# A change to a kernel

A Trainium2 kernel in Tile. Each change is traced through the code before it is run; then its result is given, and at the end why.

## The inputs

From the reference program:

~~~python
D_MODEL = 2048
BATCH = 1
SEQ = 256
DEPTH = 2
CHUNK = 64
Q_BLOCK = 128
N_MIXERS = 2
CONV_WIDTH = 31
N_HEADS = 16
QK_NOPE_DIM = 128
QK_ROPE_DIM = 64
V_HEAD_DIM = 128
Q_LORA_RANK = 512
KV_LORA_RANK = 512
D_FF = 4 * D_MODEL
ROPE_THETA = 10000.0
NORM_EPS = 1e-6
LN_EPS = 1e-5
N_CONV_LAYERS = (DEPTH + 1) // 2
N_MLA_LAYERS = DEPTH // 2
kernel_name = "hybrid_conformer_conv_mla_sqrelu_trunk"
_drawn_inputs = setup_inputs
def setup_inputs(seed: int = 0) -> dict:
    key = jax.random.key(seed)
    ks = iter(jax.random.split(key, 32))
    f32 = jnp.float32
    def dense(shape, fan_in):
        return jax.random.normal(next(ks), shape, f32) * (fan_in ** -0.5)
    def gain(shape):
        return 1.0 + 0.02 * jax.random.normal(next(ks), shape, f32)
    def bias(shape):
        return 0.02 * jax.random.normal(next(ks), shape, f32)
    Nc, Nm, D = N_CONV_LAYERS, N_MLA_LAYERS, D_MODEL
    x = jax.random.normal(next(ks), (BATCH, SEQ, D), f32)
    positions = jnp.broadcast_to(jnp.arange(SEQ, dtype=jnp.int32)[None, :], (BATCH, SEQ))
    return {
        "x": x,
        "positions": positions,
        "norm_mixer_g": gain((DEPTH, D)),
        "norm_mlp_g": gain((DEPTH, D)),
        "conv_w_pw1": dense((Nc, D, 2 * D), D),
        "conv_b_pw1": bias((Nc, 2 * D)),
        "conv_w_dw": dense((Nc, CONV_WIDTH, D), CONV_WIDTH),
        "conv_b_dw": bias((Nc, D)),
        "conv_ln_g": gain((Nc, D)),
        "conv_ln_b": bias((Nc, D)),
        "conv_w_pw2": dense((Nc, D, D), D),
        "conv_b_pw2": bias((Nc, D)),
        "mla_w_in": dense((Nm, D, Q_LORA_RANK + KV_LORA_RANK + QK_ROPE_DIM), D),
        "mla_q_norm_g": gain((Nm, Q_LORA_RANK)),
        "mla_kv_norm_g": gain((Nm, KV_LORA_RANK)),
        "mla_w_q_up": dense((Nm, Q_LORA_RANK, N_HEADS * (QK_NOPE_DIM + QK_ROPE_DIM)), Q_LORA_RANK),
        "mla_w_kv_up": dense((Nm, KV_LORA_RANK, N_HEADS * (QK_NOPE_DIM + V_HEAD_DIM)), KV_LORA_RANK),
        "mla_w_o": dense((Nm, N_HEADS * V_HEAD_DIM, D), N_HEADS * V_HEAD_DIM),
        "mlp_w1": dense((DEPTH, D, D_FF), D),
        "mlp_w2": dense((DEPTH, D_FF, D), D_FF),
        "final_norm_g": gain((D,)),
    }
def setup_inputs(seed=0):
    import zlib
    import numpy as np
    out = dict(_drawn_inputs(seed))
    spreads = {}
    factors = {'norm_mixer_g': 4.019,
     'conv_b_pw1': 4.105,
     'conv_ln_g': 3.94,
     'conv_ln_b': 4.626,
     'conv_b_pw2': 2.671,
     'mla_q_norm_g': 8.0,
     'mla_kv_norm_g': 8.0,
     'final_norm_g': 2.905}
    for name, (base, spread) in spreads.items():
        noise = np.random.default_rng([zlib.crc32(name.encode()), seed]).standard_normal(out[name].shape)
        drawn = base * np.exp(spread * noise) if base else spread * noise
        out[name] = __import__('jax').numpy.asarray(drawn.astype(out[name].dtype))
    for name, factor in factors.items():
        out[name] = (out[name] * factor).astype(out[name].dtype)
    return out
~~~

## The kernel

This version passes the check below. Parts that the changes do not touch are left out, as marked.

~~~python
import math
from contextlib import ExitStack
from fractions import Fraction
import concourse.bass as bass
import concourse.tile as tile
from concourse import mybir
from concourse._compat import with_exitstack
from concourse.masks import make_identity
F32 = mybir.dt.float32
F32R = mybir.dt.float32r
BF16 = mybir.dt.bfloat16
I32 = mybir.dt.int32
AF = mybir.ActivationFunctionType
ALU = mybir.AluOpType
AX = mybir.AxisListType
P = 128
D = 2048
KC = D // P
T = 2
S = T * P
FF = 4 * D
NB = 512
NNB = D // NB
W = 31
PAD = W - 1
H = 16
DN = 128
DR = 64
DV = 128
QR = 512
KR = 512
CHUNK = 64
PARTS = 4
PAD_CONST = 24
PAD_SMALL = 32
PAD_RIGHT = 48
PAD_KV = 8
PAD_O = 56
WB = 6
LOOK = WB // 2 - 1
LAST_PE = 22
SIDE = 2
LAST_SIDE = (3, 6, 4)
JOIN = 14
LEAD = 7
LOOK_UP = 5
REST = (16, 18, 22)
LAST_REST = (20, 17, 0)
FILL_AT = (5, 15)
MIX_ONE, MIX_FIRST, MIX_SECOND = (0, 2, 2, 1, 1, 2, 2, 2), (0, 2, 2, 1, 1, 2, 1, 1, 2), (2, 2, 1, 1, 2, 1, 1, 2)
N_S, N_G = 8, 4
SEVENS = tuple(((2, 3, 4, 5, 6, 7),) * 3 + (last,) for last in ((0, 2, 4), (0, 2)))
MADE = tuple(((0, 2, 1, 3, 4, 5, 6, 7),) * 3 + (last,) for last in ((0, 1, 2, 3, 5, 4, 6, 7), range(8)))
LATE_G = ((5, 6, 7), (4, 5, 6, 7))
N_WARM = 14
N_WARM_LN = (8, 26, 14)
EPS = 1e-6
LN_EPS = 1e-5
SCALE = (DN + DR) ** -0.5
NEG = -1.0e30
TWO_PI = 2.0 * math.pi
def two_pi_parts(n, bits=6):
    rest = Fraction("6.283185307179586476925286766559005768394338798750")
    parts, lsb = [], Fraction(1, 8)
    for _ in range(n):
        q = (rest // lsb) * lsb
        parts.append(float(q))
        rest -= q
        lsb /= 1 << bits
    return parts
PI_PARTS = two_pi_parts(9)
# ... lines 72 to 98 left out
):
    nc = tc.nc
    PSUM = bass.MemoryType.PSUM
    const = ctx.enter_context(tc.tile_pool(name="const", bufs=1))
    main = ctx.enter_context(tc.tile_pool(name="main", bufs=1))
    wpool = ctx.enter_context(tc.tile_pool(name="wpool", bufs=2))
    small = ctx.enter_context(tc.tile_pool(name="small", bufs=2))
    psum, psum_cx = {}, [ExitStack()]
    def repool(name, **banks):
        psum_cx[0].close()
        psum_cx[0] = ExitStack()
        psum.clear()
        for kind, n in banks.items():
            psum[kind] = psum_cx[0].enter_context(tc.tile_pool(name=kind + name, bufs=n, space=PSUM, reuse_waits="tile"))
    ctx.callback(lambda: psum_cx[0].close())
    const.tile([P, PAD_CONST], F32, name="pad_const")
    small.tile([P, PAD_SMALL], F32, tag="pad_small", name="pad_small", bufs=1)
    edge = ctx.enter_context(tc.tile_pool(name="edge", bufs=1, side="right"))
    pad_right = edge.tile([P, PAD_RIGHT], F32, name="pad_right")
    nc.gpsimd.memset(pad_right, 0.0)
    uid = [0]
    def nm(s):
        uid[0] += 1
        return f"{s}_{uid[0]}"
    def acc_tile():
        return psum["acc"].tile([P, NB], F32, tag="acc", name=nm("acc"))
    def tr_tile():
        return psum["tr"].tile([P, NB], F32, tag="tr", name=nm("tr")) if "tr" in psum else acc_tile()
    def load(srcs, nj, pool=None):
        shape = [P, nj, sum(src.shape[-1] for src in srcs)]
        if pool is None:
            raw = wpool.tile(shape, F32, tag="raw", name=nm("raw"), bufs=3)
        else:
            raw = pool.tile(shape, F32, tag="more", name=nm("raw"), bufs=1)
        at = 0
        for src in srcs:
            nc.sync.dma_start(raw[:, :, at : at + src.shape[-1]], src)
            at += src.shape[-1]
        return raw
    def split_half(raw, h, eng):
        _, nj, cols = raw.shape
        js = slice(h * nj // 2, (h + 1) * nj // 2)
        hi = wpool.tile([P, nj // 2, cols], F32R, tag="hi", name=nm("hi"), bufs=WB)
        lo = wpool.tile([P, nj // 2, cols], F32R, tag="lo", name=nm("lo"), bufs=WB)
        nc.scalar.activation(hi, raw[:, js, :], AF.Copy)
        eng.tensor_tensor(lo, raw[:, js, :], hi.bitcast(F32), op=ALU.subtract)
        return hi, lo
    def split(raw, eng):
        half = raw.shape[1] // 2
        parts = [split_half(raw, h, eng) for h in range(2)]
        def at_j(j):
            hi, lo = parts[j // half]
            return hi[:, j % half, :], lo[:, j % half, :]
        return at_j
    def load_split(srcs, nj):
        return split(load(srcs, nj), nc.vector)
    def rows(w, k0, nk, c0, n):
        return w[k0 * P : (k0 + nk) * P, c0 : c0 + n].rearrange(
            "(j p) n -> p j n", p=P
        )
    def mm3(ps, sh, sl, mh, ml, start, stop):
        nc.tensor.matmul(ps, sh, mh, start=start, stop=False)
        nc.tensor.matmul(ps, sl, mh, start=False, stop=False)
        nc.tensor.matmul(ps, sh, ml, start=False, stop=stop)
    def hi_part(ps, hi, scale=1.0):
        nc.scalar.activation(hi, ps, AF.Copy, scale=scale)
    def lo_part(ps, hi, lo, scale=None):
        if scale is None:
            nc.vector.tensor_tensor(lo, ps, hi.bitcast(F32), op=ALU.subtract)
        else:
            nc.vector.scalar_tensor_tensor(
                out=lo, in0=ps, scalar=scale, in1=hi.bitcast(F32), op0=ALU.mult, op1=ALU.subtract
            )
    def rsqrt(ms, n, eps, name):
        v = small.tile([P, n], F32, tag=f"v{name}", name=nm("v"))
        y = small.tile([P, n], F32, tag=f"y{name}", name=nm("y"))
        t = small.tile([P, n], F32, tag=f"t{name}", name=nm("t"))
        nc.vector.tensor_scalar(v, ms, scalar1=eps, scalar2=None, op0=ALU.add)
        nc.scalar.activation(t, v, AF.Sqrt)
        nc.vector.reciprocal(y, t)
        nc.vector.scalar_tensor_tensor(out=t, in0=y, scalar=-0.5, in1=y, op0=ALU.mult, op1=ALU.mult)
        nc.vector.tensor_tensor(t, t, v, op=ALU.mult)
        nc.vector.scalar_tensor_tensor(out=y, in0=t, scalar=1.5, in1=y, op0=ALU.add, op1=ALU.mult)
        return y
    def warm(fn):
        w = small.tile([P, 1], F32, tag="warm", name=nm("warm"))
        nc.scalar.activation(w, ident[:, 0:1], fn)
    def keep_warm(src, n):
        pt = acc_tile()
        for i in range(n):
            nc.tensor.transpose(pt[:, i % 4 * P : (i % 4 + 1) * P], src, ident)
    def rms_rstd(ssq, n_parts, dim, name):
        ms = small.tile([P, T], F32, tag=f"ms{name}", name=nm("ms"))
        if n_parts > 1:
            nc.vector.tensor_reduce(ms, ssq, axis=AX.X, op=ALU.add)
            nc.vector.tensor_scalar(ms, ms, scalar1=1.0 / dim, scalar2=None, op0=ALU.mult)
        else:
            nc.vector.tensor_scalar(ms, ssq[:, :, 0], scalar1=1.0 / dim, scalar2=None, op0=ALU.mult)
        return rsqrt(ms, T, EPS, name)
# ... lines 198 to 212 left out
    xs = main.tile([P, T, D], F32, name="xs")
# ... lines 214 to 221 left out
    ident = const.tile([P, P], F32, name="ident")
    make_identity(nc, ident)
    def stage_rows(pool, srcs, queue):
        stage = pool.tile([P, P], F32, tag="stage", name=nm("stage"), bufs=6)
        at = 0
        for v, r in srcs:
            queue.dma_start(stage[at : at + r, :], v.rearrange("a (c p) -> (a c) p", p=P))
            at += r
        return stage
    def turn(dst, stage):
        n = dst.shape[-1]
        pt = tr_tile()
        nc.tensor.transpose(pt[:, :n], stage[:n, :], ident[:n, :n])
        nc.vector.tensor_copy(dst, pt[:, :n])
    n_vecs, n_vecs2 = (sum(r for _, r in v) for v in (vec_rows, vec_rows2))
    vecs = const.tile([P, n_vecs], F32, name="vecs")
    vecs2 = const.tile([P, n_vecs2], F32, name="vecs2")
# ... lines 239 to 243 left out
    def right_pool(name, bufs):
        xt_cx[0].close()
        xt_cx[0] = ExitStack()
        return xt_cx[0].enter_context(tc.tile_pool(name=name, bufs=bufs, side="right", reuse_waits="tile"))
    ctx.callback(lambda: xt_cx[0].close())
    def open_xt(name):
        pool = right_pool(name, 1)
        xt[:] = [
            pool.tile([P, KC // NNB, 2 * S], F32R, name=nm("xt")) for _ in range(NNB)
        ]
    xhl = lambda k: xt[k // 4][:, k % 4, :]
    xh = lambda k: xhl(k)[:, :S]
    xl = lambda k: xhl(k)[:, S:]
    open_xt("xt0")
    scratch = main.tile([P, NB], F32, name="scratch")
    xh_kt = lambda k, t: xh(k)[:, t * P : (t + 1) * P]
    xl_kt = lambda k, t: xl(k)[:, t * P : (t + 1) * P]
    def residual_stage(last, gain, r_scale=None):
        ssq = small.tile([P, T, NNB], F32, tag="ssq", name=nm("ssq")) if last else None
        def add(n, ps, t):
            sl = slice(n * NB, (n + 1) * NB)
            if r_scale is None:
                nc.vector.tensor_tensor(xs[:, t, sl], ps[t], xs[:, t, sl], op=ALU.add)
            else:
                nc.vector.scalar_tensor_tensor(
                    out=xs[:, t, sl], in0=ps[t], scalar=r_scale[:, t : t + 1], in1=xs[:, t, sl],
                    op0=ALU.mult, op1=ALU.add,
                )
        def prepare(n, only=None):
            sl = slice(n * NB, (n + 1) * NB)
            if last:
                if gain is not None:
                    for j in range(2):
                        to_T(xs, 4 * n + 2 * j, xh, xl, gain)
                for t in range(T) if only is None else [only]:
                    nc.scalar.activation(scratch, xs[:, t, sl], AF.Square, accum_out=ssq[:, t, n : n + 1])
        return ssq, add, prepare
    def product_A(w, k_lo, nk, hi, lo, add, prepare, blocks=range(NNB), due=(), finish=None, before=None):
# ... lines 282 to 286 left out
            def products(u, t):
                for j in range(4):
                    k = 4 * u + j
                    mm3(ps[t], hi(k, t), lo(k, t), *wjs[u](j), k == 0, k == nk - 1)
# ... lines 291 to 314 left out
    NPAIR = FF // P // PARTS // 2
    A11, A22, A12, S3, S1, S2, S4 = range(7)
    class Unit:
        def __init__(self, src, nj, chunks):
            self.src, self.nj, self.chunks = src, nj, chunks
    class Chunk:
        def __init__(self, prep, run, after=(), now=None):
            self.prep, self.run, self.after, self.now, self.tight = prep, run, after, now, False
    def hi_lo(n):
        return [wpool.tile([P, n, NB], F32R, tag=c, name=nm(c), bufs=WB) for c in ("hi", "lo")]
    def split_into(parts, src):
        nc.scalar.activation(parts[0], src, AF.Copy)
        nc.vector.tensor_tensor(parts[1], src, parts[0].bitcast(F32), op=ALU.subtract)
    def stream(chunks, todo, pool):
        units = list(dict.fromkeys(unit for unit, _ in chunks))
        raws, parts, late, homes = {}, {}, [], {}
        def start(home):
            if len(raws) < len(units):
                unit = units[len(raws)]
                homes[unit] = home
                raws[unit] = load([unit.src], unit.nj, home)
        done = [0]
        def prep():
            n = done[0]
            if n == len(chunks):
                return
            done[0] += 1
            unit, c = chunks[n]
            held = late[:]
            late.clear()
            more = unit.chunks[c].prep(raws[unit], parts.setdefault(unit, {}))
            if more is not None:
                late.append(more)
            for fn in held:
                fn()
            if c == unit.last_read:
                start(homes[unit])
        for home in (None, None, None, pool):
            start(home)
        for n, (unit, c) in enumerate(chunks):
            chunk = unit.chunks[c]
            while done[0] < min(n + (LOOK_UP if chunk.tight else WB), len(chunks)):
                if todo:
                    todo.pop(0)()
                prep()
            if done[0] == len(chunks):
                while late:
                    late.pop(0)()
                for fn in todo[: 2 if n < len(chunks) - 1 else None]:
                    todo.remove(fn)
                    fn()
            chunk.run(parts[unit])
            if chunk.now is not None:
                chunk.now()
            todo += chunk.after
        while todo:
            todo.pop(0)()
    def mlp(layer, ssq, next_gain, finish=None, before=None, last_w1=None):
        w1, w2 = mlp_w1[layer], mlp_w2[layer]
        r2 = small.tile([P, T], F32, tag="r2", name=nm("r2"))
        made_stage, pre, first_tiles = [], [], {}
        def u_tile():
            return first_tiles.pop("u", None) or mp.tile([P, 2, 2 * S], F32, tag="U", name=nm("U"), bufs=2)
        def f_tile():
            return first_tiles.pop("f", None) or mp.tile([P, 8, P], F32, tag="W", name=nm("W"), bufs=1)
        def up_units(hs, q, p, extra):
            sevens = SEVENS[layer][q]
            held = {}
            def up_unit(b):
                ps = []
                def chunk(h):
                    def prep(raw, parts):
                        parts[h] = [a.rearrange("p a (j n) -> p (a j) n", n=P) for a in hi_lo(2)]
                        split_into(parts[h], raw[:, 8 * h : 8 * h + 8, :])
                    def run(parts):
                        if not ps:
                            ps.append(acc_tile())
                        wh, wl = parts.pop(h)
                        for j in range(8):
                            k = 8 * h + j
                            nc.tensor.matmul(ps[0], wh[:, j, :], xhl(k), start=k == 0, stop=False)
                            nc.tensor.matmul(ps[0][:, :S], wl[:, j, :], xh(k), start=False, stop=k == KC - 1)
                    def out():
                        if b == 0:
                            held["u"] = u_tile()
                        nc.scalar.activation(held["u"][:, b, :], ps[0], AF.Copy)
                    if h == 0:
                        return Chunk(prep, run)
                    return Chunk(prep, run, [add, square, forms, part] + extra if b == 1 else [], now=out)
                unit = Unit(rows(w1, 0, KC, ((q * NPAIR + p) * 2 + b) * P, P), KC, [chunk(h) for h in range(2)])
                unit.last_read = 1
                return unit
            def add():
                v = held["u"][:, :, :S]
                nc.vector.tensor_tensor(v, v, held["u"][:, :, S:], op=ALU.add)
            def square():
                v = held["u"][:, :, :S]
                nc.scalar.activation(v, v, AF.Relu)
                if p in sevens:
                    held["f"] = f = f_tile()
                    nc.scalar.activation(f[:, 0:4, :].rearrange("p (b t) n -> p b (t n)", b=2), v, AF.Square)
                    held["src"], shape, tag, n = f[:, 1:8, :], [P, 7, P], "s", N_S
                else:
                    nc.scalar.activation(v, v, AF.Square)
                    held["src"], shape = v, [P, 2, S]
                    tag, n = ("s", N_S) if q == PARTS - 1 and p in LATE_G[layer] else ("g", N_G)
                held["hl"] = [mp.tile(shape, F32R, tag=tag + c, name=nm(tag + c), bufs=n) for c in "hl"]
            def forms():
                if p in sevens:
                    f = held["f"]
                    nc.vector.tensor_tensor(
                        f[:, 4:6, :], f[:, 0:1, :].broadcast_to([P, 2, P]), f[:, 1:3, :], op=ALU.subtract
                    )
                    nc.vector.tensor_tensor(f[:, 6, :], f[:, 1, :], f[:, 5, :], op=ALU.subtract)
                    nc.vector.tensor_tensor(f[:, 7, :], f[:, 3, :], f[:, 6, :], op=ALU.subtract)
            def part():
                hs[p] = held["hl"]
                split_into(hs[p], held["src"])
            return [up_unit(b) for b in range(2)]
        def down_units(hs, q, n2, held, final):
# ... lines 435 to 446 left out
            def xs_add(n, src, t):
                sl = slice(n * NB, (n + 1) * NB)
                nc.vector.scalar_tensor_tensor(
                    out=xs[:, t, sl], in0=src, scalar=r2[:, t : t + 1], in1=xs[:, t, sl], op0=ALU.mult, op1=ALU.add
                )
            def mm(name, sh, sl, mh, ml, stop):
                if name not in banks:
                    banks[name] = acc_tile()
                mm3(banks[name], sh, sl, mh, ml, name not in seen, stop)
                seen.add(name)
            def plain(p, k, part, n, t):
                gh, gl = (a[:, k, t * P : (t + 1) * P] for a in hs[p])
                bs = n - na
                mm(outs[t, n], gh, gl, part[0][:, bs, :], part[1][:, bs, :], (final or (t, n) == (0, na)) and p == last_plain and k == 1)
            def early():
                while todo:
                    todo.pop(0)()
                s1, s5 = (a[:, i, :] for a in [u_tile()] for i in range(2))
                uv = mp.tile([P, 2, NB], F32, tag="W", name=nm("W"), bufs=1)
                u, v = uv[:, 0, :], uv[:, 1, :]
                def first():
                    nc.scalar.activation(s1, banks["P1"], AF.Copy)
                    nc.scalar.activation(s5, banks["Q5"], AF.Copy)
                    nc.vector.tensor_tensor(u, s1, banks["Q6"], op=ALU.subtract)
                    nc.vector.tensor_tensor(v, u, banks["Q7"], op=ALU.subtract)
                def second():
                    xs_add(nb, s1, 1)
                    xs_add(nb, v, 0)
                def third():
                    nc.vector.tensor_tensor(u, s5, u, op=ALU.subtract)
                    nc.vector.tensor_tensor(v, s5, v, op=ALU.subtract)
                def fourth():
                    xs_add(na, u, 1)
                    xs_add(na, v, 0)
                return [first, second, third, fourth]
            def end():
                if not final:
                    xs_add(na, banks.pop("Q0"), 0)
                    seen.remove("Q0")
                    return
                for t, n in ((0, nb), (1, nb), (1, na), (0, na)):
                    xs_add(n, banks[outs[t, n]], t)
                if last:
                    pre.extend((prepare, n) for n in (na, nb))
            def finale():
                before(nssq)
                for t in range(T):
                    for n in (nb, na):
                        for p, parts in kept:
                            for k in range(2):
                                plain(p, k, parts[k], n, t)
                        xs_add(n, banks[outs[t, n]], t)
                        prepare(n, t)
                    finish(nssq, t)
            def next_prepare():
                if pre:
                    fn, n = pre.pop(0)
                    fn(n)
            def plain_unit(p):
                def chunk(k):
                    def prep(raw, parts):
                        parts[k] = hi_lo(2)
                        split_into(parts[k], raw[:, k, :].rearrange("p (b n) -> p b n", b=2))
                    def run(parts):
                        if tail and p >= NPAIR - 3:
                            if k == 0:
                                kept.append((p, parts))
                            if p == last_plain and k == 1:
                                finale()
                            return
                        for t in range(T):
                            for n in (na, nb):
                                plain(p, k, parts[k], n, t)
                    after = []
                    if p == NPAIR - 2 and last and n2 == NNB // 2 - 1:
                        after = [next_prepare]
                    if k == 1 and p == last_plain and not tail:
                        return Chunk(prep, run, now=end)
                    return Chunk(prep, run, after)
                return [chunk(k) for k in range(2)], 1
            def seven_unit(p):
                x, tt = [], []
                gh_gl = lambda f: (a[:, f, :] for a in hs[p])
                def run(names):
                    def fn(parts):
                        for name, f, key, i in names:
                            part = parts[key]
                            mm(name, *gh_gl(f), part[0][:, i, :], part[1][:, i, :],
                               final and p == last_seven and name in ("P1", "Q5", "Q6", "Q7"))
                    return fn
                def one(raw, parts):
                    x.append(raw.rearrange("p j (b n) -> p (j b) n", b=2))
                    tt.append(mp.tile([P, 2, NB], F32, tag="T", name=nm("T"), bufs=1))
                    parts["one"] = hi_lo(1)
                    nc.vector.tensor_tensor(
                        tt[0], x[0][:, 0:1, :].broadcast_to([P, 2, NB]), x[0][:, 1:3, :], op=ALU.add
                    )
                    split_into(parts["one"], x[0][:, 1:2, :])
                def two(raw, parts):
                    parts["two"] = hi_lo(2)
                    split_into(parts["two"], x[0][:, 2:4, :])
                def t13(raw, parts):
                    parts["t13"] = hi_lo(2)
                    split_into(parts["t13"], tt[0])
                    for i in range(2):
                        nc.vector.tensor_tensor(tt[0][:, i, :], tt[0][:, 0, :], x[0][:, 2 + i, :], op=ALU.add)
                def t24(raw, parts):
                    parts["t24"] = hi_lo(2)
                    return lambda: split_into(parts["t24"], tt[0])
                return [
                    Chunk(one, run([("P1", A11, "one", 0)])),
                    Chunk(two, run([("Q3", S4, "two", 0), ("P2", A12, "two", 1)])),
                    Chunk(t13, run([("Q5", S1, "t13", 0), ("Q7", S3, "t13", 1)])),
                    Chunk(
                        t24, run([("Q6", S2, "t24", 0), ("P4", A22, "t24", 1)]),
                        now=todo_early if final and p == last_seven else None,
                    ),
                ], 2
            def todo_early():
                first, *others = early()
                first()
                todo[:0] = others
            made = []
            for p in range(NPAIR):
                chunks, last_read = seven_unit(p) if p in sevens else plain_unit(p)
                unit = Unit(rows(w2, 2 * (q * NPAIR + p), 2, na * NB, 2 * NB), 2, chunks)
                unit.last_read = last_read
                made.append(unit)
            return made
        with ExitStack() as cx:
            mp = cx.enter_context(tc.tile_pool(name=f"mp{layer}", bufs=1, reuse_waits="tile"))
            todo, chunks = [], []
            def norm():
                r = rms_rstd(ssq, NNB, D, "n")
                nc.vector.tensor_tensor(r2, r, r, op=ALU.mult)
            def put(unit, cs=None):
                chunks.extend((unit, c) for c in (range(len(unit.chunks)) if cs is None else cs))
            def ups(hs, q):
                end = norm if q == 0 else last_w1 if q == PARTS - 1 else None
                return [
                    unit for p in MADE[layer][q]
                    for unit in up_units(hs, q, p, [end] if p == MADE[layer][q][-1] and end is not None else [])
                ]
            hs, run, begun = {}, ({}, set()), False
            for unit in ups(hs, 0):
                put(unit)
            for q in range(PARTS):
                now, hs = hs, {}
                more = ups(hs, q + 1) if q < PARTS - 1 else []
                for n2 in ((0, 1) if q % 2 else (1, 0)):
                    final = q == PARTS - 1 or n2 == 1 - q % 2
                    units = down_units(now, q, n2, run, final)
                    order = SEVENS[layer][q]
                    plain = [p for p in range(NPAIR) if p not in order]
# ... lines 601 to 618 left out
                    if final:
                        run = ({}, set())
            with tc.manual_schedule():
                first_tiles.update(u=u_tile(), f=f_tile())
                stream(chunks, todo, mp)
            return made_stage[0][0], [lambda fn=fn, n=n: fn(n) for fn, n in pre]
    with ExitStack() as cx:
        cv = cx.enter_context(tc.tile_pool(name="cv", bufs=1, reuse_waits="tile"))
        cv2 = cx.enter_context(tc.tile_pool(name="cv2", bufs=2, reuse_waits="tile"))
# ... lines 628 to 631 left out
        NW = W * KC // 4
        w_dw = cv.tile([P, W * KC], F32, name="w_dw")
        vecs_rows = stage_rows(cv, vec_rows, nc.scalar)
        xn = cv.tile([P, T, D], F32, tag="tok", name="xn")
        b2 = cv.tile([P, D], F32, name="b2")
        cn = cv.tile([P, T, D], F32, tag="tok", name="cn")
        sh = cv.tile([P, KC, S], F32R, name="sh")
        sl_ = cv.tile([P, KC, S], F32R, name="sl_")
        stats = cv.tile([P, T, KC // 2, 6], F32, name="stats")
        UC = 2
        NU = UC * KC
        raws, wjs = {}, {}
        def conv_load(n):
            if n < NU:
                c, k = n // UC, n % UC * 8
                raws[n] = load(
                    [rows(conv_w_pw1[0], k, 8, c * P, P), rows(conv_w_pw1[0], k, 8, D + c * P, P)], 8
                )
            elif n < NU + KC // 2:
                raws[n] = load([rows(conv_w_pw2[0], 2 * (n - NU), 2, 0, 2 * NB)], 2)
        def conv_half(n, h):
            if n < NU + KC // 2:
                wjs[n, h] = split_half(raws[n], h, nc.gpsimd if 0 < n + h and (n, h) < (NU + 1, 1) else nc.vector)
        def conv_split(n):
            conv_half(n, 0)
            conv_half(n, 1)
        def conv_w(n, j):
            half = raws[n].shape[1] // 2
            hi, lo = wjs[n, j // half]
            return hi[:, j % half, :], lo[:, j % half, :]
        def conv_mm(c, k0, nk=4):
            for k in range(k0, k0 + nk):
                wh, wl = conv_w(UC * c + k // 8, k % 8)
                for b in range(2):
                    bs = slice(b * P, (b + 1) * P)
                    o = pss[c][b][:, :S]
                    nc.tensor.matmul(o, wh[:, bs], xh(k), start=k == 0, stop=False)
                    nc.tensor.matmul(o, wh[:, bs], xl(k), start=False, stop=False)
                    nc.tensor.matmul(o, wl[:, bs], xh(k), start=False, stop=k == KC - 1)
        pss, ubs, pcs, cas, cts, sides, left = {}, {}, {}, {}, {}, {}, {}
        rest = lambda c: LAST_REST[c - KC + 3] if c > KC - 4 else REST[min(c, 2)]
        n_side = lambda c: LAST_SIDE[c - KC + 3] if c > KC - 4 else SIDE
        tap = lambda c, w: w_dw[:, w * KC + c : w * KC + c + 1]
        def sum_tile():
            return psum["sum"].tile([P, NB], F32, tag="sum", name=nm("sum"))
        def ca_part(c):
            if c // 2 not in cas:
                cas[c // 2] = cv2.tile([P, 2 * S], F32, tag="ca", name=nm("ca"))
            return cas[c // 2][:, c % 2 * S : (c % 2 + 1) * S]
        def glu(c):
            ub = ubs[c] = cv2.tile([P, PAD + S], F32, tag="ub", name=nm("ub"), bufs=3)
            (nc.vector if c == KC - 1 else nc.gpsimd).memset(ub[:, 0:PAD], 0.0)
            sg = cv2.tile([P, S], F32, tag="sg", name=nm("sg"), bufs=1)
# ... lines 685 to 690 left out
            else:
                vb = cv2.tile([P, S], F32, tag="vb", name=nm("vb"), bufs=1)
                nc.scalar.activation(vb, va[:, :S], AF.Identity, bias=b_pw1[:, c : c + 1])
                nc.gpsimd.tensor_tensor(ub[:, PAD:], vb, sg, op=ALU.mult)
        def product(c, w):
            pr = cv2.tile([P, S], F32, tag="tp", name=nm("tp"), bufs=sum(LAST_SIDE))
            nc.scalar.activation(pr, ubs[c][:, w : w + S], AF.Copy, scale=tap(c, w))
            return pr
        def diag(c, w):
            dg = cv2.tile([P, P], F32, tag="dg", name=nm("dg"), bufs=LAST_PE)
            nc.scalar.activation(dg, ident, AF.Copy, scale=tap(c, w))
            return dg
        dgs, last_sum, turns = [], [], {}
        def last_products(w0, w1):
            for w in range(w0, w1):
                nc.tensor.matmul(
                    last_sum[0], dgs[w], ubs[KC - 1][:, w : w + S], start=w == 0, stop=w == LAST_PE - 1
                )
        def start_sum(c):
# ... lines 710 to 724 left out
            left[c] = list(range(w + n, W))
            left[c].insert(min(JOIN, len(left[c]) - 1), None)
        def side_sum(c):
            ps = sides[c]
            step = 1
            while step < len(ps):
                for i in range(0, len(ps) - step, 2 * step):
                    nc.gpsimd.tensor_tensor(ps[i], ps[i], ps[i + step], op=ALU.add)
                step *= 2
        def dve_tap(c):
# ... lines 735 to 745 left out
            if not left[c]:
                if c == KC - 1:
                    half = cv2.tile([P, S], F32, tag="half", name=nm("half"), bufs=1)
# ... lines 749 to 757 left out
        def dve_taps(c, fill):
            n, last = 0, turns.get("last")
            lead = 0 if c in (0, KC - 1) else LEAD
            while sum(len(v) for v in left.values()) > rest(c):
                ready = [k for k in sorted(left) if left[k] and (k < c or n >= lead)]
                if not ready:
                    break
                if ready[-1] == KC - 1 and len(left[KC - 1]) == 1 and len(ready) > 1:
                    ready.pop()
                k = next((k for k in ready[:2] if k != last), None)
# ... lines 768 to 779 left out
        def to_tokens(c):
            if c % 2 == 0:
                cts[c // 2] = acc_tile() if c == KC - 2 else tr_tile()
            ct = cts[c // 2]
            for t in range(T):
                q = 2 * t + c % 2
                nc.tensor.transpose(
                    ct[:, q * P : (q + 1) * P], ca_part(c)[:, t * P : (t + 1) * P], ident
                )
        def ln_stats(c):
            fill = []
            if c % 2 == 1:
                ct = cts[c // 2]
                for t in range(T):
                    fill.append(
                        lambda t=t: nc.vector.bn_stats(stats[:, t, c // 2, :], ct[:, t * S : (t + 1) * S])
                    )
                fill.append(lambda: nc.scalar.activation(
                    cn[:, :, (c - 1) * P : (c + 1) * P], ct.rearrange("p (t n) -> p t n", t=T), AF.Copy
                ))
            return fill
# ... lines 801 to 803 left out
        for i in range(4):
            w_rows.append(cv.tile([P, P], F32, tag="stage", name=nm("stage"), bufs=6))
# ... lines 806 to 810 left out
        with tc.manual_schedule():
            warm(AF.Sqrt)
            xst = cv.tile([P, NNB, 6], F32, name="xst")
            xsq = cv.tile([P, 2], F32, name="xsq")
            xmv = cv.tile([P, 2], F32, name="xmv")
            ms0 = cv.tile([P, T], F32, name="ms0")
# ... lines 817 to 830 left out
            def norm0(n):
                for t in range(T):
                    nc.vector.tensor_scalar(
                        xn[:, t, n * NB : (n + 1) * NB], xs[:, t, n * NB : (n + 1) * NB],
                        scalar1=r0[:, t : t + 1], scalar2=None, op0=ALU.mult,
                    )
            def turn0(n):
                for j in range(2):
                    pt = acc_tile() if n == 2 else sum_tile() if n == 1 or j == 1 else None
                    to_T(xn, 4 * n + 2 * j, xh, xl, g_mix[0], pt)
# ... lines 841 to 863 left out
            for c in range(1, KC + 1):
# ... lines 865 to 867 left out
                fill = ln_stats(c - 4 if c < KC else KC - 3) if c > 3 else []
                fill, copies = fill[:T], fill[T:]
                if c < KC:
                    pss[c] = [acc_tile() for _ in range(2)]
# ... lines 872 to 882 left out
                else:
# ... lines 884 to 887 left out
                    conv_load(n + 4)
                for f in copies:
                    f()
                if c < KC:
                    conv_mm(c, 8)
                    if c > KC - 4:
                        dgs.extend(diag(KC - 1, w) for w in range(len(dgs), min(len(dgs) + 8, LAST_PE)))
                    if c > 2:
                        to_tokens(c - 3)
# ... lines 897 to 904 left out
            mv = small.tile([P, T, 2], F32, tag="mv", name=nm("mv"))
# ... lines 906 to 911 left out
            def ln_norm(jj):
                ks = slice(2 * jj * P, (2 * jj + 2) * P)
                for t in range(T):
                    nc.vector.tensor_scalar(
                        cn[:, t, ks], cn[:, t, ks], scalar1=mv[:, t, 0:1], scalar2=rl[:, t : t + 1],
                        op0=ALU.subtract, op1=ALU.mult,
                    )
            def ln_swish(jj):
# ... lines 920 to 935 left out
                nc.vector.tensor_tensor(sl_[:, ks, :], sp, sh[:, ks, :].bitcast(F32), op=ALU.subtract)
            sh_kt = lambda k, t: sh[:, k, t * P : (t + 1) * P]
            sl_kt = lambda k, t: sl_[:, k, t * P : (t + 1) * P]
            NP = KC // 2
            for jj in range(3):
# ... lines 941 to 963 left out
        ssq, add, prepare = residual_stage(True, g_mlp[0])
# ... lines 965 to 968 left out
    HR = DR // 2
    with tc.tile_pool(name="rt", bufs=1, reuse_waits="tile") as rt:
        pos_i = rt.tile([P, T], I32, name="pos_i")
        nc.scalar.dma_start(pos_i, positions[0].rearrange("(t p) -> p t", p=P))
        pos = rt.tile([P, T], F32, name="pos")
        nc.vector.tensor_copy(pos, pos_i)
        fr = rt.tile([P, HR], F32, name="fr")
        nc.scalar.dma_start(fr, inv_freq[0:1, :].partition_broadcast(P))
        an = rt.tile([P, T, HR], F32, name="an")
        for t in range(T):
            nc.vector.tensor_scalar(an[:, t, :], fr, scalar1=pos[:, t : t + 1], scalar2=None, op0=ALU.mult)
        MAGIC = 1.5 * 2.0**23
        BIG = 2048.0
        k1 = rt.tile([P, T, HR], F32, name="k1")
        k2 = rt.tile([P, T, HR], F32, name="k2")
        an2 = rt.tile([P, T, HR], F32, name="an2")
        def turns(dst, src, unit):
            nc.vector.tensor_scalar(
                dst, src, scalar1=1.0 / (TWO_PI * unit), scalar2=MAGIC, op0=ALU.mult, op1=ALU.add
            )
            nc.vector.tensor_scalar(dst, dst, scalar1=MAGIC, scalar2=unit, op0=ALU.subtract, op1=ALU.mult)
        def off(dst, src, k, i):
            nc.vector.scalar_tensor_tensor(
                out=dst, in0=k, scalar=-PI_PARTS[i], in1=src, op0=ALU.mult, op1=ALU.add
            )
# ... lines 994 to 1010 left out
        nc.vector.tensor_scalar(
            an, an, scalar1=3.1415925, scalar2=-3.1415925, op0=ALU.min, op1=ALU.max
        )
        sin = const.tile([P, T, HR], F32, name="sin")
        cos = const.tile([P, T, HR], F32, name="cos")
# ... lines 1016 to 1020 left out
    with ExitStack() as cx:
        at = cx.enter_context(tc.tile_pool(name="at", bufs=1, reuse_waits="tile"))
        at2 = cx.enter_context(tc.tile_pool(name="at2", bufs=2, reuse_waits="tile"))
        def rope(dst, src, t, nh, eng):
            a, b = src[:, :, 0:HR], src[:, :, HR:DR]
            cb = cos[:, t : t + 1, :].broadcast_to([P, nh, HR])
            sb = sin[:, t : t + 1, :].broadcast_to([P, nh, HR])
            m = [at2.tile([P, 4, HR], F32, tag=f"m{i}", name=nm("m"), bufs=1)[:, :nh, :] for i in range(4)]
            eng.tensor_tensor(m[0], a, cb, op=ALU.mult)
            eng.tensor_tensor(m[1], b, sb, op=ALU.mult)
            eng.tensor_tensor(m[2], b, cb, op=ALU.mult)
            eng.tensor_tensor(m[3], a, sb, op=ALU.mult)
            eng.tensor_tensor(dst[:, :, 0:HR], m[0], m[1], op=ALU.subtract)
            eng.tensor_tensor(dst[:, :, HR:DR], m[2], m[3], op=ALU.add)
        HG = 4
        NG = H // HG
        DQ = DN + DR
        NKV = (KR + DR) // 2
        NJ = 4
        wq4 = mla_w_q_up[0].rearrange("(j p) (h n) -> p j h n", p=P, n=DQ)
        units, pieces = [], {}
        def unit(key, srcs, shape):
            pieces[key] = len(units)
            units.append((srcs, shape))
        for u in range(KC // 2):
# ... lines 1046 to 1048 left out
        def kv_unit(g, i):
            unit(("kvu", g, i), [rows(mla_w_kv_up[0], 0, NJ, (g * HG + 2 * i) * (DN + DV), 2 * (DN + DV))],
                 [P, NJ, 2 * (DN + DV)])
        def q_units(g):
            hs = slice(g * HG, (g + 1) * HG)
            qn = ("qn", g), [wq4[:, j : j + 1, hs, :DN] for j in range(NJ)], [P, NJ, HG * DN]
            qp = ("qp", g), [wq4[:, j : j + 1, hs, DN:] for j in range(NJ)], [P, NJ, HG * DR]
            for u in (qn, qp) if g == 1 else (qp, qn):
                unit(*u)
# ... lines 1058 to 1069 left out
        def u_load(n):
            if n < len(units):
                srcs, shape = units[n]
                raw = raws[n] = wpool.tile(shape, F32, tag="raw", name=nm("raw"), bufs=3)
                for i, src in enumerate(srcs):
                    dst = raw if len(srcs) == 1 else raw[:, i : i + 1, :]
                    if len(src.shape) == 4:
                        dst = dst.rearrange("p j (h n) -> p j h n", h=src.shape[2])
                    nc.sync.dma_start(dst, src)
        def u_split(n, h):
            if n < len(units):
                parts[n, h] = split_half(raws[n], h, nc.vector)
        def w_at(key, j):
            n = pieces[key]
            half = units[n][1][1] // 2
            hi, lo = parts[n, j // half]
            return hi[:, j % half, :], lo[:, j % half, :]
        def start_unit(key, h):
            n = pieces[key]
            pending.append((n + LOOK, h))
        pending = []
        def prefetch(n=9):
            while pending and n > 0:
                n -= 1
                u, h = pending.pop(0)
                u_split(u, h)
                if h == 1:
                    u_load(u + 3)
        pad_kv = at.tile([P, PAD_KV], F32, name="pad_kv")
        nc.gpsimd.memset(pad_kv, 0.0)
        kvh = at.tile([P, KR // P, S], F32R, name="kvh")
        kvl = at.tile([P, KR // P, S], F32R, name="kvl")
        qh = at.tile([P, QR // P, S], F32R, name="qh")
        ql = at.tile([P, QR // P, S], F32R, name="ql")
        kpA = at.tile([P, S], F32R, name="kpA")
        kpB = at.tile([P, S], F32R, name="kpB")
        qpB = [at.tile([P, HG, S], F32R, name=f"qpB{i}") for i in range(2)]
# ... lines 1107 to 1117 left out
        pad_o = at.tile([P, PAD_O], F32, name="pad_o")
        nc.gpsimd.memset(pad_o, 0.0)
        oh = at.tile([P, H, S], F32R, name="oh")
        ol = at.tile([P, H, S], F32R, name="ol")
        kvh_k, kvl_k, qh_k, ql_k = (lambda k, a=a: a[:, k, :] for a in (kvh, kvl, qh, ql))
        def squares(src, dim):
            sq = small.tile([P, T, 1], F32, tag="sq", name=nm("sq"))
            for t in range(T):
                nc.scalar.activation(scratch, src[:, t, :dim], AF.Square, accum_out=sq[:, t, :])
            return sq
        def normed(src, dim, sq):
            rr = rms_rstd(sq, 1, dim, "m")
            for t in range(T):
                nc.vector.tensor_scalar(
                    src[:, t, :dim], src[:, t, :dim], scalar1=rr[:, t : t + 1], scalar2=None, op0=ALU.mult
                )
        gp = []
        kTs, vvs, qTs, qps, qpAs = {}, {}, {}, {}, {}
        def parts_tile(tag):
            return [gp[0].tile([P, HG, S], F32R, tag=tag + c, name=nm(tag + c)) for c in "hl"]
        def in_parts(o, parts, i):
            hi_part(o, parts[0][:, i, :])
            lo_part(o, parts[0][:, i, :], parts[1][:, i, :])
        def kv_piece(g, i, c):
            key = ("kvu", g, i)
            if i == 0 and c == 0:
                kTs[g] = parts_tile("kT")
                vvs[g] = gp[0].tile([P, T, HG * DV], F32, tag="vv", name=nm("vv"))
# ... lines 1146 to 1179 left out
        def qp_piece(g, t):
# ... lines 1181 to 1189 left out
            qp = at2.tile([P, HG, DR], F32, tag="qp", name=nm("qp"))
            rope(qp, qr, t, HG, nc.gpsimd)
            hl = qps[g, t] = at2.tile([P, HG, 2, DR], F32R, tag="qhl", name=nm("qhl"))
            later.append([4 if g == 0 else 3, lambda: qp_parts(qp, hl)])
        later = []
        def piece(work):
            due = list(later)
            work()
            for e in due:
                e[0] -= 1
                if e[0] == 0:
                    later.remove(e)
                    e[1]()
        def qp_parts(qp, hl):
            hi_part(qp, hl[:, :, 0, :])
            nc.gpsimd.tensor_tensor(hl[:, :, 1, :], qp, hl[:, :, 0, :].bitcast(F32), op=ALU.subtract)
        def qp_turn(g, m):
# ... lines 1207 to 1214 left out
            if m == 0:
                qpAs[g] = gp[0].tile([P, HG, S], F32R, tag="qpA", name=nm("qpA"))
# ... lines 1217 to 1220 left out
        def kv_work(g):
            return [lambda i=i, c=c: kv_piece(g, i, c) for i in range(HG // 2) for c in range(4)]
        def q_work(g):
            qn = [lambda i=i: qn_piece(g, i) for i in range(HG)]
            qp = [lambda t=t: qp_piece(g, t) for t in range(T)]
            return qn + qp if g == 1 else qp + qn
        def group_work(g):
            kv = kv_work(g)
            return q_work(g) + kv
        sides = [(0, 0, P), (1, P, S)]
        scs, prs, zss, pTs = {}, {}, {}, {}
        def scores(h):
            g, i = divmod(h, HG)
            ss = scs[h] = acc_tile()
            mx = at2.tile([P, T], F32, tag="mx", name=nm("mx"))
            zs = zss[h] = at2.tile([P, T], F32, tag="zs", name=nm("zs"))
            pr = prs[h] = at2.tile([P, 3 * P], F32, tag="pr", name=nm("pr"))
# ... lines 1238 to 1252 left out
        def weights(h):
            pr, zs = prs[h], zss.pop(h)
            nc.vector.reciprocal(zs, zs)
            for t, at_, n in sides:
                q = pr[:, at_ : at_ + n]
                nc.vector.tensor_scalar(q, q, scalar1=zs[:, t : t + 1], scalar2=None, op0=ALU.mult)
        def weights_turn(h):
            pr = prs.pop(h)
            pt = tr_tile()
            for b in range(3):
                nc.tensor.transpose(pt[:, b * P : (b + 1) * P], pr[:, b * P : (b + 1) * P], ident)
            pT = pTs[h] = gp[0].tile([P, 3 * P], F32, tag="pT", name=nm("pT"))
            nc.scalar.activation(pT, pt[:, : 3 * P], AF.Copy)
        def values(h):
            g, i = divmod(h, HG)
            pT = pTs.pop(h)
            vs = slice(i * DV, (i + 1) * DV)
            o = acc_tile()[:, :S]
            nc.tensor.matmul(o, vvs[g][:, 0, vs], pT[:, :S], start=True, stop=False)
            nc.tensor.matmul(o[:, P:], vvs[g][:, 1, vs], pT[:, S:], start=False, stop=True)
            hi_part(o, oh[:, h, :])
            lo_part(o, oh[:, h, :], ol[:, h, :])
        oh_kt = lambda k, t: oh[:, k, t * P : (t + 1) * P]
        ol_kt = lambda k, t: ol[:, k, t * P : (t + 1) * P]
        ps_o = []
        def o_piece(k):
            m, j = divmod(k, 2)
            if k == 0:
                ps_o.extend([[acc_tile() for _ in range(T)] for _ in range(2)])
            start_unit(("o", m), j)
            wh, wl = w_at(("o", m), j)
            for b in range(2):
                bs = slice(b * NB, (b + 1) * NB)
                for t in range(T):
                    mm3(ps_o[b][t], oh_kt(k, t), ol_kt(k, t), wh[:, bs], wl[:, bs], k == 0, k == H - 1)
        with tc.manual_schedule():
# ... lines 1289 to 1294 left out
            ckv = at.tile([P, T, KR + DR], F32, tag="cx", name="ckv")
# ... lines 1296 to 1315 left out
            for k in range(KC):
# ... lines 1317 to 1325 left out
                if k == 3:
                    normed(ckv, KR, sq)
                    kps = []
                    for t in range(T):
                        kp = at2.tile([P, 1, DR], F32, tag="kp", name=nm("kp"), bufs=1)
                        rope(kp, ckv[:, t : t + 1, KR:], t, 1, nc.vector)
                        hhl = at2.tile([P, 3, DR], F32R, tag="hhl", name=nm("hhl"))
# ... lines 1333 to 1347 left out
            cq = at.tile([P, T, QR], F32, tag="cx", name="cq")
# ... lines 1349 to 1376 left out
            for g in range(NG):
                for i in range(HG):
                    h = g * HG + i
                    n = -(-len(work) // (HG - i))
                    todo, work = work[:n], work[n:]
                    scores(h)
                    piece(todo.pop(0))
                    prefetch(1)
                    piece(todo.pop(0))
                    if h > 0:
                        weights_turn(h - 1)
# ... lines 1388 to 1392 left out
                    prefetch(1)
                    for w in todo:
                        piece(w)
                        prefetch(1)
                if g + 2 < NG:
                    work = group_work(g + 2)
                elif g + 2 == NG:
                    work = [lambda k=k: o_piece(k) for k in range(H - HG)]
            weights_turn(H - 1)
            values(H - 2)
# ... lines 1403 to 1409 left out
        ssq, add, prepare = residual_stage(True, g_mlp[1])
# ... lines 1411 to 1415 left out
    def load_gain():
        fp = right_pool("fin", 1)
        fin["g"] = gf = fp.tile([P, D], F32, name="gf")
        nc.scalar.dma_start(gf, final_norm_g.rearrange("(a n) -> a n", a=1).partition_broadcast(P))
    def gained(t, n):
        sl = slice(n * NB, (n + 1) * NB)
        nc.vector.tensor_tensor(xs[:, t, sl], xs[:, t, sl], fin["g"][:, sl], op=ALU.mult)
    def finish(ssq, t):
        v = small.tile([P, 1], F32, tag="msf", name=nm("ms"))
        w = small.tile([P, 1], F32, tag="wsf", name=nm("ws"))
        y = small.tile([P, 1], F32, tag="ysf", name=nm("ys"))
        q = small.tile([P, 1], F32, tag="qsf", name=nm("qs"))
        n = NNB - 1
        nc.vector.scalar_tensor_tensor(
            out=part[t], in0=ssq[:, t, n : n + 1], scalar=1.0 / D, in1=part[t], op0=ALU.mult, op1=ALU.add
        )
        n = NNB - 2
        nc.vector.tensor_scalar(v, ssq[:, t, n : n + 1], scalar1=1.0 / D, scalar2=part[t], op0=ALU.mult, op1=ALU.add)
        nc.scalar.activation(w, v, AF.Sqrt)
        nc.vector.reciprocal(y, w)
# ... lines 1436 to 1438 left out
        for n in range(NNB):
# ... lines 1440 to 1446 left out
            nc.sync.dma_start(out[0, t * P : (t + 1) * P, n * NB : (n + 1) * NB], ob)
    part = []
    def before(ssq):
        for t in range(T):
            m = small.tile([P, 1], F32, tag="msp", name=nm("msp"))
            nc.vector.tensor_reduce(m, ssq[:, t, : NNB // 2], axis=AX.X, op=ALU.add)
            nc.vector.tensor_scalar(m, m, scalar1=1.0 / D, scalar2=EPS, op0=ALU.mult, op1=ALU.add)
            part.append(m)
            for n in range(NNB // 2):
                gained(t, n)
    mlp(1, ssq, None, finish, before, load_gain)
_INS = [
# ... lines 1459 to 1462 left out
def kernel(**inputs):
# ... lines 1464 to 1470 left out
    for name, a in given.items():
        arrays[f"in_{name}"] = a
        args.append(nc.dram_tensor(f"in_{name}", a.shape, mybir.dt.from_np(a.dtype), kind="ExternalInput").ap())
    args.append(nc.dram_tensor("out_0", (1, S, D), F32, kind="ExternalOutput").ap())
# ... lines 1475 to 1479 left out
~~~

## The check

Each version is built for the chip and then run in the instruction-level simulator with its race detector on. The run must end, and the outputs must be finite and agree with the reference within bounds. A version can fail by a data race, a semaphore race, a deadlock, NaN or inf, wrong values, a read of memory that it has not written, or a refusal by the build. The simulator fills memory that was never written with NaN and refuses most reads of bytes that still belong to an earlier tile. Tile gives a tile its slot at its first write; tiles of one tag take their slots in the order in which the code first writes them, while other ready work may be reordered; a deadlock over slots is found when the kernel is built.

## Change 1, to the kernel above

~~~diff
--- before.py
+++ after.py
@@ -400,7 +400,7 @@
                         nc.scalar.activation(held["u"][:, b, :], ps[0], AF.Copy)
                     if h == 0:
                         return Chunk(prep, run)
-                    return Chunk(prep, run, [add, square, forms, part] + extra if b == 1 else [], now=out)
+                    return Chunk(prep, run, [add, lambda: None, square, forms, part] + extra if b == 1 else [], now=out)
                 unit = Unit(rows(w1, 0, KC, ((q * NPAIR + p) * 2 + b) * P, P), KC, [chunk(h) for h in range(2)])
                 unit.last_read = 1
                 return unit
@@ -464,9 +464,10 @@
                 s1, s5 = (a[:, i, :] for a in [u_tile()] for i in range(2))
                 uv = mp.tile([P, 2, NB], F32, tag="W", name=nm("W"), bufs=1)
                 u, v = uv[:, 0, :], uv[:, 1, :]
-                def first():
+                def copies():
                     nc.scalar.activation(s1, banks["P1"], AF.Copy)
                     nc.scalar.activation(s5, banks["Q5"], AF.Copy)
+                def first():
                     nc.vector.tensor_tensor(u, s1, banks["Q6"], op=ALU.subtract)
                     nc.vector.tensor_tensor(v, u, banks["Q7"], op=ALU.subtract)
                 def second():
@@ -478,7 +479,7 @@
                 def fourth():
                     xs_add(na, u, 1)
                     xs_add(na, v, 0)
-                return [first, second, third, fourth]
+                return [copies, first, second, third, fourth]
             def end():
                 if not final:
                     xs_add(na, banks.pop("Q0"), 0)
@@ -563,8 +564,8 @@
                     ),
                 ], 2
             def todo_early():
-                first, *others = early()
-                first()
+                copies, *others = early()
+                copies()
                 todo[:0] = others
             made = []
             for p in range(NPAIR):
~~~

### Trace

1. The hunks, in order.
 - `up_unit`: the b == 1 after-list grows from `[add, square, forms, part] + extra` to `[add, lambda: None, square, forms, part] + extra`. It touches only the queue `todo`, and through it the issue order around U, W, "s"/"g" tiles and hi/lo.
 - `early`: the two scalar copies leave `first` and become `copies`; the returned list has five entries. Touches s1, s5 (tag U, bufs=2), banks P1, Q5, Q6, Q7, and uv (tag W, bufs=1).
 - `todo_early`: runs `copies` at once and puts the other four at the front of `todo`.

2. Names. `copies, *others = early()` binds copies, and others = [first, second, third, fourth]. Between them they close over u, v, s1, s5, banks. s1 and s5 are written by `copies` before `first` reads s1 and `third` reads s5 in issue order. `u_tile()` is called once inside `early`; tag W is allocated there too, but its slot comes at its first write, now inside `first`.

3. When do the others run? `todo_early` is the `now` of the t24 chunk of the last seven, only if `final`. In `stream`, `chunk.run(parts[unit])`, then `chunk.now()`, then `todo += chunk.after`. Next trip, n+1: `while done[0] < min(n + WB, len(chunks))` does `todo.pop(0)()` then `prep()`. Steady state: one prep per trip, hence one todo per trip. Before: first at now; second, third, fourth on trips 1, 2, 3. After: first on trip 1, second 2, third 3, fourth 4. Everything is one trip later.

4. Do banks get reused meanwhile? After the last seven come plain units of the same n2: SEVENS with 6 entries leave 2 plain pairs, each 2 chunks: 4 trips. The plain chunks accumulate into `banks[outs[t, n]]`; `outs` is in the left-out lines 435-446. `seen` decides start. New accumulators come from `acc_tile()`, whose slot waits for release of its old tile; the release depends on all accessors. The risk is a later acc_tile whose first write on TensorE precedes, in issue order, the delayed reader of its old slot. `manual_schedule` keeps the written order, so such a write would wait for a read on VectorE.

5. Can that wait close a cycle? Live tiles in a final run: P1, Q5, Q6, Q7 plus Q3, P2, P4 and possibly Q0: names P1, Q3, P2, Q5, Q7, Q6, P4 are seven. The plain `outs` must map onto names among these, since `end` reads `banks[outs[t, n]]`, and `(t, n) == (0, na)` matches Q0 in the nonfinal case: `banks.pop("Q0")`. So Q0 is the eighth accumulator. PSUM has 8 banks. In a final run, Q0 for (0, na) is requested on the first plain chunk: if Q0 was popped earlier by the nonfinal end, `mm` calls `acc_tile()` anew. At 8 banks, 7 are held plus Q0: it fits, provided the up-chunks interleaved do not also need a bank.

6. Next bank requests: an up unit's `ps.append(acc_tile())` on its h == 0 run, or the next run's P1. If the chunk right after t24 were an up chunk needing the bank of P1, freed by `copies` (s1 read), that read was issued at t24 in both versions. Q6 and Q7 are now read by `first` in trip n+1's while loop, which precedes `chunk.run` of n+1. So Q6 and Q7 reads are issued before any matmul of the next chunk, given the while loop iterates on that trip.

7. Does it iterate? `done[0] < min(n + LOOK_UP if tight else WB)`. After trip n of a nontight chunk done = n+6; trip n+1 needs n+7: one pop. If n+1 is tight, min is n+6: no pop, so `first` is postponed. Which chunks are tight is set in left-out lines 601-618. With final and a short end, `done == len(chunks)` pops two per trip instead. A tight chunk after t24 would leave Q6/Q7 unread; Q5 and P1 are already drained and released by `copies`, so two banks are free in issue order for up tiles.

8. Does todo overflow the fence? Before a new run's reuse, `early` first drains `todo`: `while todo: todo.pop(0)()`. So the queued uses of old U and W tiles are issued before s1 and uv are taken.

9. W and U against up units: `f_tile` takes W (bufs=1) in `square`, appended to `todo` behind others because `todo[:0] = others` puts them first; uv's last reader `fourth` thus precedes any later `square`. But `held["u"] = u_tile()` is taken in `out`, a `now`, not queued. 10. Step 9 leaves the queue's rate unchecked, and the first hunk changes it. Is one pop per trip enough for the added no-op? The first `for unit in ups(hs, 0): put(unit)` puts 8 pairs, 4 chunks each, consecutively: 32 trips. Each pair used to queue 4 tasks, exactly one per trip; now it queues 5. The pair at position p ends at trip 4p+3; its task i runs at trip 4 + 5p + i, so the backlog grows by one each pair.

11. Set against U, bufs=2: the pair at p+2 writes U by `held["u"] = u_tile()` and the ACT copy in `out` at trip 4(p+2)+1 = 4p+9, taking the slot of pair p. `MADE` is 0, 2, 1, ...; position 2 is pair 1, not in `SEVENS`, so `held["src"] = v` and `part` (task 4) still reads U at trip 5·2+8 = 18. The new write comes at trip 17. For a seven pair at position 4, `square` (task 2) runs at trip 26, the write at 25; at position 5, 31 against 29. Even one extra pop where tight chunks end cannot save position 5.

12. Consequence: on ScalarE, a strict FIFO, the `out` copy waits for a U slot whose release needs `square` or `split_into`, both with ACT instructions later on that queue. The old tile cannot be released. With the old count, position 2's `part` ran at trip 4·2+7 = 15, before 17.

13. Weighing. The moved copies close on steps 6 and 9 as far as printed lines go; tight chunks and `outs` remain unseen. The no-op entry overfills the queue and makes ScalarE wait on itself in the first layer's first up phase, on every schedule since the order is manual. The forecast is a deadlock over U's slots, found when the kernel is built.

Verdict before the run: it deadlocks (chance of passing: 4 in 100).

### Result

The version deadlocked.

~~~text
DeadlockException: Deadlock detected!
Tile U_558_4328 (needed by I-4329, InstActivation from kernel.py::400) is waiting for a slot of tag 'U' of pool 'mp0' (bufs=2); all of that tag's slots are held by U_528_4136, U_543_4234.
Tile raw_561_4336 (needed by I-4337, InstDMACopy from kernel.py::135) is waiting for a slot of tag 'more' of pool 'mp0' (bufs=1); all of that tag's slots are held by raw_531_4142.
If the tiles on a line above must be live at the same time, raise bufs= for their tag or give some of them another tag.
  line 1476, in kernel: with tile.TileContext(nc) as tc:
~~~

## Trying a fix

Steps 10 to 12 found it. `U_558_4328`, written by `out` at line 400, needs a slot held by `U_528_4136` or `U_543_4234`; five tasks per pair outrun one pop per trip. `raw_561_4336` waits on `raw_531_4142` behind it. The repair tried here returns to four entries while keeping the pause before `square`.

~~~diff
--- before.py
+++ after.py
@@ -401,5 +401,5 @@
                     if h == 0:
                         return Chunk(prep, run)
-                    return Chunk(prep, run, [add, lambda: None, square, forms, part] + extra if b == 1 else [], now=out)
+                    return Chunk(prep, run, [add, lambda: None, square, lambda: (forms(), part())] + extra if b == 1 else [], now=out)
                 unit = Unit(rows(w1, 0, KC, ((q * NPAIR + p) * 2 + b) * P, P), KC, [chunk(h) for h in range(2)])
                 unit.last_read = 1
~~~

Four entries per pair match four chunks, so the backlog stays level and `part` again runs at trip 15, before the U write at trip 17. `forms` still precedes `part`, and W changes hands in the same order. The remaining risk is the fourth delayed task of `todo_early`: with left-out tight chunks it could hold Q6 or Q7 too long, though `copies` has already freed two banks. That risk looks small. Chance of passing: 86 in 100.

The patched version passed the check.

The patched version was run only in the build and the simulator, not on a chip. It cures the fault there: four entries meet four chunks again. The pause before `square` stays; the separate turn for `part` after `forms` goes. Deleting the empty entry would also restore four. The forecast's "fourth delayed task" is wrong: Q6 and Q7 are read by `first`. Its tight chunks rest on left-out lines.

## Why change 1 failed

The rule, from the code and the message: under a manual order the last reader of a reused slot must not stand behind the slot's next writer in the same engine's queue, nor depend on work that does. Here `out` and the copy in `part` are both on ScalarE. `stream` pops one entry of `todo` per chunk in the steady state, while `out` writes U outside that queue. In the original kernel, four entries against a pair's four chunks kept the reader ahead of the writer.

On a chip. The build stops while the instructions are being ordered, so no program exists and nothing reaches a chip.

The trace in hindsight. Steps 10 and 11 decided it; 18 against 17 and the earlier 15 recount correctly, and step 12's order matches the message.

Step 4 is false in part: "SEVENS with 6 entries leave 2 plain pairs, each 2 chunks: 4 trips". The last quarter is also final, and there `SEVENS` has three entries in layer 0 and two in layer 1, leaving five and six plain pairs, 10 and 12 chunks.

Steps 4, 5 and 7 rested on left-out lines: `outs`, the chunk order and which chunks are tight; Q0 as the eighth bank was a guess. The patched version keeps `copies` apart from `first`, so in the build and the simulator the moved bank reads do no harm.

To carry over. When an entry is added to a work queue drained at a fixed rate per chunk, recount entries against chunks per period, and compare the delayed last reader of each reused slot with the next writer that is issued outside the queue.
